# A change to a kernel

A Trainium2 kernel in raw Bass. Each change is traced through the code before it is run; then its result is given, and at the end why.

## The inputs

From the reference program:

~~~python
D_MODEL = 1024
BATCH = 1
SEQ = 512
DEPTH = 1
RWKV_HEAD_DIM = 64
RWKV_HEADS = D_MODEL // (2 * RWKV_HEAD_DIM)
RWKV_WIDTH = RWKV_HEADS * RWKV_HEAD_DIM
DECAY_LORA = 64
ICLR_LORA = 64
GATE_LORA = 128
GN_EPS = 64e-5
N_DIR = 2
DA_HEAD_DIM = 64
DA_HEADS = D_MODEL // (4 * DA_HEAD_DIM)
DA_V_DIM = 2 * DA_HEAD_DIM
DA_QK_WIDTH = DA_HEADS * 2 * DA_HEAD_DIM
DA_V_WIDTH = DA_HEADS * DA_V_DIM
SUBLN_EPS = 1e-5
Q_BLOCK = 128
ROPE_THETA = 500000.0
ROPE_DIM = DA_HEAD_DIM // 4
D_FF = 4 * D_MODEL
PLE_DIM = 256
N_BRANCH = 2
RMS_EPS = 1e-6
RWKV_COLS = 3 * RWKV_WIDTH + N_DIR * DECAY_LORA + N_DIR * ICLR_LORA + GATE_LORA
DA_COLS = 2 * DA_QK_WIDTH + DA_V_WIDTH
GATE_COLS = N_BRANCH * D_MODEL
IN_COLS = RWKV_COLS + DA_COLS + GATE_COLS
CTX_LEN = 256
GRID_W = 64
RET_HEADS = 4
RET_DK = 128
RET_DV = 128
RET_CHUNK = 128
RET_W = RET_HEADS * RET_DV
RET_SCALE = RET_DK ** -0.5
ATT_HEADS = 8
ATT_KV_HEADS = 2
ATT_GROUP = ATT_HEADS // ATT_KV_HEADS
ATT_HD = 64
EPS = 1e-6
def setup_inputs(seed=0):
    out = dict(first_inputs(seed))
    for name, value in second_inputs(seed + 1).items():
        if name != "x":
            out[name + "_2"] = value
    return out
def setup_inputs(seed=0):
    import zlib
    import numpy as np
    out = dict(_drawn_inputs(seed))
    spreads = {}
    factors = {'rwkv_w2': 8.0,
     'rwkv_a2': 7.043,
     'rwkv_k_k': 4.258,
     'rwkv_k_a': 3.56,
     'rwkv_ln_w': 4.355,
     'rwkv_ln_b': 8.0,
     'da_lk1': 5.232,
     'da_lq2': 5.833,
     'da_lk2': 8.0,
     'da_subln_w': 2.758,
     'norm_ple': 8.0,
     'c_ctx_2': 3.975,
     'norm1_g_2': 8.0,
     'norm2_g_2': 22.745,
     'ret_gn_g_2': 8.0,
     'q_norm_g_2': 8.0,
     'k_norm_g_2': 8.0,
     'final_norm_g_2': 7.596}
    for name, (base, spread) in spreads.items():
        noise = np.random.default_rng([zlib.crc32(name.encode()), seed]).standard_normal(out[name].shape)
        drawn = base * np.exp(spread * noise) if base else spread * noise
        out[name] = jnp.asarray(drawn.astype(out[name].dtype))
    for name, factor in factors.items():
        out[name] = (out[name] * factor).astype(out[name].dtype)
    return out
~~~

## The kernel

This version passes the check below. Parts that the changes do not touch are left out, as marked.

~~~python
from contextlib import ExitStack
import numpy as np
import concourse.bass as bass
from concourse import mybir
F32 = mybir.dt.float32
F32R = mybir.dt.float32r
ALU = mybir.AluOpType
ACT = mybir.ActivationFunctionType
AX_X = mybir.AxisListType.X
P = 128
D = 1024
T = 512
TC = 256
KT = D // P
# ... lines 15 to 21 left out
FF_GROUPS = 4
# ... lines 23 to 53 left out
def shape_constants():
# ... lines 55 to 67 left out
    before = [lambda row, col: row < col, lambda row, col: row > col]
# ... lines 69 to 71 left out
    for n in (1, 2, 4, 8, 16, 32):
        joined = (i[:, None] % 64 // (2 * n) == t64 // (2 * n)) & (i[:, None] % 64 // n != t64 // n)
# ... lines 74 to 90 left out
    row, col = (t // 64).astype(f), (t % 64).astype(f)
# ... lines 92 to 104 left out
STREAM = ([("w_da", n, 1, 8, True) for n in DA_ORDER] + [("w_rwkv", 12, 3, 8, True), ("w_rwkv", 0, 12, 8, True)]
# ... lines 106 to 118 left out
TILES = [(name, first + j, kt, split) for name, first, n, kt, split in STREAM for j in range(n)]
WEIGHTS = {name: (max(t for m, t, _, _ in TILES if m == name) + 1, kt) for name, _, kt, _ in TILES}
SBUF_END = 229344
RAW_SLOTS = 4
# ... lines 123 to 129 left out
class Job:
    def __init__(self, weight, moving, width=T, unit=None, bank=None):
        self.weight, self.moving, self.width, self.unit, self.bank = weight, moving, width, unit, bank
        self.key = weight if unit is None else (weight, unit)
        self.kt = TILES[weight][2] if unit is None else len(moving)
class Program:
    def __init__(self, nc, ctx, dram):
        self.nc, self.ctx, self.dram = nc, ctx, dram
        self.pair = [ctx.enter_context(nc.psum_tensor(f"pair{i}", [P, 1024], F32)) for i in range(4)]
        self.bank = [self.pair[i // 2][:, 512 * (i % 2):512 * (i % 2) + 512] for i in range(8)]
        raw_start = -(-(SBUF_END - nc.sbuf_bytes_remaining) // 32) * 32
        self.raw = self.tile("w_raw", [P, RAW_SLOTS, 1024])
        self.raw_low = nc.alloc_sbuf_tensor_at("w_raw_low", [P, RAW_SLOTS, 1024], F32R, offset=raw_start)
        self.raw_landed = [self.sem(f"raw_landed{i}") for i in range(RAW_SLOTS)]
        self.hi_made, self.lo_made = self.sem("w_hi_made"), self.sem("w_lo_made")
        self.job_done = self.sem("job_done")
        self.sum_squared, self.sum_added, self.sum_done, self.sum_log, self.sum_rstd, self.sum_hi, self.sum_lo = (
            self.sem("sum_" + k) for k in ("sq", "acc", "done", "log", "rstd", "hi", "lo"))
# ... lines 148 to 156 left out
        self.split_no = {}
        self.last_job = {}
    def sem(self, name):
        return self.ctx.enter_context(self.nc.semaphore(name))
# ... lines 161 to 165 left out
    def stage_sems_kept(self, prefix, names):
        return {k: self.sem(prefix + k) for k in names}
    def tile(self, name, shape, dtype=F32, ctx=None, side=None):
        return (ctx or self.ctx).enter_context(self.nc.sbuf_tensor(name, shape, dtype, side=side))
    def room(self, start, end):
        at = [self.room_start + int(1024 * start)]
        def tile(name, shape, dtype=F32):
            size = 4
            for n in shape[1:]:
                size *= n
            here = at[0]
            at[0] += -(-size // 32) * 32
            assert at[0] <= min(self.room_start + 1024 * end, SBUF_END), (name, at[0])
            return self.nc.alloc_sbuf_tensor_at(name, shape, dtype, offset=here)
        return tile
    def plan(self, jobs):
        self.first_job = self.jobs
        self.first_split = len(self.seq)
        for job in jobs:
            if job.key not in self.last_job:
# ... lines 186 to 188 left out
                if TILES[job.weight][3]:
# ... lines 190 to 196 left out
                    self.split_no[job.key] = len(self.seq)
# ... lines 198 to 200 left out
        n = 1 if key in self.units else 2
        before = [self.half_at[key] + i - 2 * SPLIT_SLOTS for i in range(n)]
        return max([self.last_job[self.half_user[h]] for h in before if h >= 0], default=0)
    def slot(self, key):
# ... lines 205 to 213 stand in the diff
            old = w - RAW_SLOTS
            if old >= 0 and TILES[old][3]:
                sp.wait_ge(self.lo_made, self.raw_free(old))
            elif old >= 0:
                sp.wait_ge(self.job_done, self.last_job[old])
            sp.dma_start(self.raw[:, w % RAW_SLOTS, 0:kt * P], self.dram[name][tile])\
                .then_inc(self.raw_landed[w % RAW_SLOTS], 16)
        self.streamed = max(self.streamed, min(until, len(TILES)))
    def landed(self, w):
        return self.raw_landed[w % RAW_SLOTS], 16 * (w // RAW_SLOTS + 1)
    def source(self, key):
# ... lines 225 to 229 left out
class Stage:
# ... lines 231 to 249 left out
    def late(self, n):
# ... lines 251 to 253 left out
def gemm_block(pr, hi, lo, stages, first_ahead=(), pe_after=nothing, act_after=nothing, dve_after=nothing, sp_after=nothing,
# ... lines 255 to 257 left out
    pr.plan([stage.jobs[n] for stage, n in order])
    first, first_split, splits, end = pr.first_job, pr.first_split, len(pr.seq) - pr.first_split, pr.taken
    behind()
    batches, at = [], 0
# ... lines 262 to 267 left out
    def bank(g):
        return job_of[g].bank if job_of[g].bank is not None else pr.bank[(first_bank + turns.index(g)) % BANKS]
# ... lines 270 to 277 left out
    with nc.Block() as block:
        @block.sync
        def _(sp):
# ... lines 281 to 288 left out
        def _(pe):
            pe_first(pe)
            for batch in batches:
# ... lines 292 to 300 left out
                for k, g in [(k, g) for i in range(len(pieces)) for g in batch for k in range(edges[i], edges[i + 1])]:
# ... lines 302 to 306 left out
                    slot, col = pr.slot(job.key)
# ... lines 308 to 319 left out
        def _(pool):
# ... lines 321 to 324 left out
        def _(act):
            split = split_before
            def cast():
                nonlocal split
                key = pr.seq[first_split + split]
                source, made = pr.source(key)
# ... lines 331 to 333 left out
                slot, col = pr.slot(key)
# ... lines 335 to 344 left out
        def _(dve):
            split = split_before
            def low():
                nonlocal split
                key = pr.seq[first_split + split]
                source, _ = pr.source(key)
                slot, col = pr.slot(key)
                cols = slice(col, col + source.shape[-1])
                dve.wait_ge(pr.hi_made, pr.split_no[key])
                nc.vector.tensor_tensor(lo[:, slot, cols], source, hi[:, slot, cols].bitcast(F32), ALU.subtract).then_inc(pr.lo_made, 1)
                split += 1
# ... lines 356 to 365 left out
class DiffAttention:
    def __init__(self, pr, Q, x, scratch, turned_room, out_hi, out_lo):
        self.pr, self.Q, self.out_hi, self.out_lo = pr, Q, out_hi, out_lo
# ... lines 369 to 372 left out
        self.probT, self.oT, self.small, self.lam = (
            scratch("da_" + k, shape) for k, shape in (("probT", [P, TB, T]), ("oT", [P, 4, T]), ("small", [P, 2, 8]), ("lam", [P, 8])))
# ... lines 375 to 379 left out
    def unit(self, slot):
# ... lines 381 to 388 left out
    def load(self, pool):
        nc, dram = self.pr.nc, self.pr.dram
# ... lines 391 to 403 left out
        pr, nc, s, Q = self.pr, self.pr.nc, self.s, self.Q
# ... lines 405 to 455 left out
        pr, nc, s = self.pr, self.pr.nc, self.s
# ... lines 457 to 498 left out
    def dve(self, dve, slot):
        pr, nc, s, Q, small = self.pr, self.pr.nc, self.s, self.Q, self.small
# ... lines 501 to 527 left out
        pr, nc, s = self.pr, self.pr.nc, self.s
# ... lines 529 to 554 left out
        self.pr, self.jobs, self.Q, self.beside, self.norm, self.x_in, self.consts_in, self.rstd = (
            pr, jobs, Q, beside, norm, x_in, consts_in, rstd)
# ... lines 557 to 610 left out
        self.pr, self.jobs, self.U, self.pad, self.beside, self.spill, self.rstd = pr, jobs, U, pad, beside, spill, rstd
        self.gates, self.activations = gates, activations
        self.scaled, self.own, self.added, self.zeroed = (pr.opening("shift_" + k) for k in ("scaled", "own", "added", "zeroed"))
# ... lines 614 to 618 left out
        pr, nc = self.pr, self.pr.nc
# ... lines 620 to 628 left out
    def add(self, dve, n):
        pr, nc, pad, t = self.pr, self.pr.nc, self.pad, RWKV_ORDER[n]
        U = self.U(t)
        dve.wait_ge(self.own, n + 1)
        nc.vector.scalar_tensor_tensor(U, pad[:, n % 2, 0:T], pr.param("mu_prev")(t), U, ALU.mult, ALU.add).then_inc(self.added, 1)
        dve.wait_ge(self.added, 2 * n + 1)
        nc.vector.scalar_tensor_tensor(U, pad[:, n % 2, 2:T + 2], pr.param("mu_next")(t), U, ALU.mult, ALU.add).then_inc(self.added, 1)
# ... lines 636 to 656 left out
    def __init__(self, pr, x, x_hi=None, x_lo=None, gain=None):
        self.pr, self.x, self.gain, self.x_hi, self.x_lo = pr, x, gain, x_hi, x_lo
        self.use, self.split = pr.sum_uses, pr.sum_splits
# ... lines 660 to 668 left out
        pr, nc, u = self.pr, self.pr.nc, self.use
# ... lines 670 to 681 left out
        pr = self.pr
# ... lines 683 to 685 left out
        one = pr.sum_sq[:, 0, :] if k == 1 else pr.sum_acc[:, :]
        pr.nc.vector.tensor_tensor(pr.sum_acc[:, :], one, pr.sum_sq[:, k % 2, :], ALU.add).then_inc(pr.sum_added, 1)
    def pool(self, pool):
        pr, nc, u = self.pr, self.pr.nc, self.use
# ... lines 690 to 701 left out
        pr, nc, u = self.pr, self.pr.nc, self.use
# ... lines 703 to 707 left out
        pr, nc, u = self.pr, self.pr.nc, self.use
# ... lines 709 to 711 left out
        pr, nc, u = self.pr, self.pr.nc, self.use
        act.wait_ge(pr.sum_done, u + 1)
        nc.scalar.activation(rstd, pr.bank[7], ACT.Ln, scale=1.0 / D, bias=pr.eps(0)).then_inc(pr.sum_log, 1)
    def finish_exp(self, act, rstd):
        pr, nc, u = self.pr, self.pr.nc, self.use
        act.wait_ge(pr.sum_log, u + 1)
        nc.scalar.activation(rstd, rstd, ACT.Exp, scale=-0.5).then_inc(pr.sum_rstd, 1)
# ... lines 719 to 728 left out
        self.pr, self.x, self.rstd, self.out_gain, self.first = pr, x, rstd, out_gain, first
# ... lines 730 to 732 left out
        self.squared, self.added, self.summed, self.log, self.made = (
            lambda n: (pr.sum_squared, KT * u + n), lambda n: (pr.sum_added, (KT - 2) * u + n), lambda n: (pr.sum_done, u + n),
            lambda n: (pr.sum_log, u + n), lambda n: (pr.sum_rstd, u + n))
# ... lines 736 to 743 left out
        pr, nc = self.pr, self.pr.nc
        k, half = self.steps[i]
# ... lines 746 to 757 left out
        pr, nc, cols = self.pr, self.pr.nc, self.cols(half)
# ... lines 759 to 763 left out
        pr, nc = self.pr, self.pr.nc
# ... lines 765 to 773 left out
        pr, nc, cols = self.pr, self.pr.nc, self.cols(half)
# ... lines 775 to 795 left out
        pr, nc, u = self.pr, self.pr.nc, self.use
# ... lines 797 to 799 left out
        x, hi, _ = self.parts(k)
        nc.scalar.activation(hi, x, ACT.Copy, scale=self.gain(k)).then_inc(pr.sum_hi, 1)
# ... lines 802 to 806 left out
        pr, nc = self.pr, self.pr.nc
# ... lines 808 to 817 left out
        self.pr, self.w, self.s = pr, pr.taken, len(pr.seq)
        cols, slot = slice(0, TILES[self.w][2] * P), pr.halves // 2 % SPLIT_SLOTS
        self.raw, self.hi, self.lo = pr.raw[:, self.w % RAW_SLOTS, cols], hi[:, slot, cols], lo[:, slot, cols]
    def high(self, act):
        act.wait_ge(*self.pr.landed(self.w))
        self.pr.nc.scalar.copy(self.hi, self.raw).then_inc(self.pr.hi_made, 1)
    def low(self, dve):
        dve.wait_ge(self.pr.hi_made, self.s + 1)
        self.pr.nc.vector.tensor_tensor(self.lo, self.raw, self.hi.bitcast(F32), ALU.subtract).then_inc(self.pr.lo_made, 1)
# ... lines 827 to 835 left out
        self.pr, self.first, self.parts, self.rstd, self.w_hi, self.staged, self.spill = pr, first, parts, rstd, w_hi, staged, spill
        self.hi_made, self.lo_made, self.out, self.stored = (pr.sem("gate_" + k) for k in ("hi", "lo", "out", "stored"))
# ... lines 838 to 848 left out
        at, pair = self.point_of[j] + 3, self.point_of[j] + 3 - self.start_of_pairs
# ... lines 850 to 858 left out
    def bank(self, j):
        return self.pr.bank[0 if j == 2 else 3]
    def pe(self, pe, point):
        pr, nc = self.pr, self.pr.nc
        for at in self.tiles[point]:
# ... lines 864 to 876 left out
    def high(self, act, j):
        pr = self.pr
        act.wait_ge(*pr.landed(self.first + j))
        if j >= 2:
            act.wait_ge(pr.job_done, pr.last_job[self.first + j - 2])
        pr.nc.scalar.copy(self.w_hi[:, j % 2, :], self.weight(j)).then_inc(self.hi_made, 1)
    def low(self, dve, j):
        dve.wait_ge(self.hi_made, j + 1)
        self.pr.nc.vector.tensor_tensor(self.weight_low(j), self.weight(j), self.w_hi[:, j % 2, :].bitcast(F32), ALU.subtract).then_inc(self.lo_made, 1)
    def act(self, act, point):
        pr = self.pr
# ... lines 888 to 891 left out
        pr = self.pr
# ... lines 893 to 1452 left out
                def added(p, d):
                    a = dirs[d][p % 2]
                    dve.wait_ge(s["li"], 4 * p + 2 * d + 1)
                    nc.vector.tensor_tensor(a["Lc"][:, :, :], a["Lc"][:, :, :], wide(c["ident64"]), ALU.add).then_inc(s["li"], 1)
# ... lines 1457 to 1590 left out
        self.pr, self.A, self.B, self.out_hi, self.out_lo = pr, A, B, out_hi, out_lo
# ... lines 1592 to 1596 left out
        self.small, self.qgain = room("at_small", [P, 4, 4]), spare[1]("at_qgain", [P, 1])
# ... lines 1598 to 1634 left out
        pr, nc, c, s = self.pr, self.pr.nc, self.pr.c, self.s
# ... lines 1636 to 1650 left out
        pr, nc, s = self.pr, self.pr.nc, self.s
# ... lines 1652 to 1664 left out
        pr, nc, s = self.pr, self.pr.nc, self.s
# ... lines 1666 to 1670 left out
        pr, nc, s = self.pr, self.pr.nc, self.s
# ... lines 1672 to 1694 left out
        pr, nc, s = self.pr, self.pr.nc, self.s
# ... lines 1696 to 1705 left out
        pr, nc, c, s = self.pr, self.pr.nc, self.pr.c, self.s
# ... lines 1707 to 1743 left out
        pr, nc, c, s = self.pr, self.pr.nc, self.pr.c, self.s
# ... lines 1745 to 1779 left out
        pr, nc, c, s = self.pr, self.pr.nc, self.pr.c, self.s
# ... lines 1781 to 1826 left out
        self.pr, self.V = pr, V
# ... lines 1828 to 1833 left out
        (self.rope_in, self.landed, self.rate, self.lg, self.cw_made, self.exp, self.made, self.sin, self.cos, self.roped, self.centring_made) = (
            pr.sem("decay_" + k) for k in ("rope_in", "in", "rate", "lg", "cw", "exp", "made", "sin", "cos", "roped", "centring"))
# ... lines 1836 to 1867 left out
        for half in range(2):
# ... lines 1869 to 1908 left out
def second_attention(pr, V, W, A, B, a_hi, a_lo, o, sq, decays, low, high, room, spare):
# ... lines 1910 to 1912 left out
    if True:
# ... lines 1914 to 1918 left out
        S = t("scores", [P, 2, TB, T])
# ... lines 1920 to 1924 left out
        if True:
# ... lines 1926 to 1998 left out
            def act_work(act, cast):
# ... lines 2000 to 2026 left out
                for h in range(H):
                    j = h - 1
                    for d in range(2):
                        if h:
                            act.wait_ge(s["o"], h)
                        nc.scalar.activation(dq[:, d, :], steps[:, d, :], ACT.Exp,
                                             scale=sm[:, 5, 4 * d + h:4 * d + h + 1]).then_inc(s["e2"], 1)
# ... lines 2034 to 2140 left out
        self.pr, self.U, self.u_gate, self.g2, self.rstd, self.y_hi, self.y_lo = pr, U, u_gate, g2, rstd, y_hi, y_lo
        self.first_out, self.summed, self.normed = (pr.passing("ro_" + k) for k in ("first_out", "summed", "normed"))
# ... lines 2143 to 2208 left out
class MergeDa(Stage):
# ... lines 2210 to 2241 left out
    def late(self, n):
        return n >= 3
class MergeRwkv(Stage):
# ... lines 2245 to 2259 left out
    def low(self, dve, n):
        dve.wait_ge(self.hi, n + 1)
        self.pr.nc.vector.tensor_tensor(self.m_lo[:, n, :], self.G[:, 8 + n, :], self.m_hi[:, n, :].bitcast(F32), ALU.subtract)\
            .then_inc(self.lo, 1)
# ... lines 2264 to 2276 left out
    def late(self, n):
# ... lines 2278 to 2321 left out
class Modulation:
# ... lines 2323 to 2336 left out
    def load(self, pool):
        for i in range(MOD_PARTS * KT):
            if i >= MOD_SLOTS:
                pool.wait_ge(self.added, self.used(i - MOD_SLOTS))
            pool.dma_start(self.w[:, i % MOD_SLOTS, :], self.pr.dram["w_mod"][i]).then_inc(self.landed[i % MOD_SLOTS], 16)
    def add(self, dve, n):
        nc, total = self.pr.nc, len(self.steps)
        for j in range(min(total, total * n // self.spread), min(total, total * (n + 1) // self.spread)):
            part, k, row = self.steps[j]
            i = KT * part + k
            acc, w, c = self.acc[:, row, :], self.w[:, i % MOD_SLOTS, :], self.cc[:, row, k:k + 1]
            dve.wait_ge(self.landed[i % MOD_SLOTS], 16 * (i // MOD_SLOTS + 1))
            combo = self.combos.index((part, row))
            if k == 0:
                if part:
                    dve.wait_ge(self.transposed, combo if part > 1 else row + 1)
                nc.vector.tensor_scalar(acc, w, c, None, ALU.mult).then_inc(self.added, 1)
            else:
                dve.wait_ge(self.added, j - (1 if part < 2 else 0))
                nc.vector.scalar_tensor_tensor(acc, w, c, acc, ALU.mult, ALU.add).then_inc(self.added, 1)
            if k == KT - 1:
                dve.wait_ge(self.added, j + 1)
                if combo:
                    dve.wait_ge(self.summed, combo)
                nc.vector.transpose(self.turned[:, :], acc).then_inc(self.transposed, 1)
                dve.wait_ge(self.transposed, combo + 1)
                nc.vector.tensor_reduce(self.sums[:, combo, :], self.turned[:, :].rearrange("p (b i) -> p b i", i=32), AX_X, ALU.add)\
                    .then_inc(self.summed, 1)
    def begin(self, dve):
        self.pr.nc.vector.tensor_reduce(self.select[:, :], self.pr.c["ident"].rearrange("p (a j) -> p j a", j=32), AX_X, ALU.add)\
            .then_inc(self.made, 1)
    def reduce(self, pe, combo):
        pe.wait_ge(self.summed, combo + 1)
        pe.wait_ge(self.made, 1)
        part, row = self.combos[combo]
# ... lines 2372 to 2377 left out
    def finish(self, dve):
# ... lines 2379 to 2385 left out
        for i, (row, part, gain) in enumerate(((0, 1, "norm1"), (1, 1, "norm1"), (0, 4, "norm2"))):
            nc.vector.scalar_tensor_tensor(pr.gains[:, i, :], pr.mod[:, row, KT * part:KT * (part + 1)], 1.0,
# ... lines 2388 to 2390 left out
        nc.vector.tensor_tensor(pr.gains[:, 4, :], pr.param_cols("norm_final"), pr.param_cols("norm_final"), ALU.mult)\
            .then_inc(self.made, 1)
        dve.wait_ge(self.made, 8)
        nc.vector.tensor_scalar_add(pr.gains[:, 4, :], pr.gains[:, 4, :], RMS_EPS).then_inc(self.made, 1)
# ... lines 2395 to 2402 stand in the diff
        x_hi, x_lo = parts
        early, late = slice(0, TC), slice(TC, T)
        quarter = lambda k, cols: [(x_hi[:, k + i, cols], x_lo[:, k + i, cols]) for i in range(KT // 2)]
        self.moving = {"b11": quarter(0, early), "b21": quarter(KT // 2, early), "b22": quarter(KT // 2, late)}
# ... lines 2407 to 2414 stand in the diff
    def job(self, w, Q, i):
        pr = self.pr
        source, moving, bank = self.UNITS[i]
# ... lines 2418 to 2428 stand in the diff
        return Q // 4 + self.first
    def parts(self, Q):
        return (self.ff.relu, self.ff.sq)[Q % 2]
    def quarters(self, Q):
# ... lines 2433 to 2459 stand in the diff
            self.pr.nc.scalar.activation(part, part, ACT.Square).then_inc(self.squared, 1)
    def high(self, act, Q, t):
        ff, g = self.ff, self.group(Q)
        act.wait_ge(self.squared, 2 * Q + 1 + t)
        if g >= 2:
            act.wait_ge(self.pr.job_done, ff.first_done + ff.last_down[g - 2])
# ... lines 2466 to 2473 stand in the diff
            dve.wait_ge(self.copied, Q + 1)
            if Q == 0:
                dve.wait_ge(ff.sq_made, KT * self.first)
            else:
# ... lines 2478 to 2489 stand in the diff
            nc.vector.tensor_tensor(c[:, 1:3, :], both, c[:, 1:3, :], ALU.add).then_inc(self.joined, 1)
    def low(self, dve, Q, t):
        ff, g = self.ff, self.group(Q)
# ... lines 2493 to 2521 stand in the diff
    def __init__(self, pr, name, x, moving, f_hi, f_lo, relu, sq, norm, gate=None, modulation=None, mod_from=None, of=None, beside=None):
        self.beside, self.early = beside, nothing
        self.pr, self.x, self.f_hi, self.f_lo, self.relu, self.sq = pr, x, f_hi, f_lo, relu, sq
        self.norm, self.gate, self.modulation, self.mod_from, self.of = norm, gate, modulation, mod_from, of
        self.relu_made, self.sq_made, self.hi, self.lo, self.added = (pr.sem(f"{name}_{k}") for k in ("relu", "sq", "hi", "lo", "added"))
        order = self.order = [(kind, g, j, half) for i, (kind, g) in enumerate(ff_order()) for j in range(8)
                              for half in ((0, 1) if i == 0 and j < self.halved else (None,))
                              if not (self.paired and kind == "up" and g >= self.paired.first)]
# ... lines 2530 to 2535 left out
        weights = [(kind, g, j) for kind, g in ff_order() for j in range(8)]
# ... lines 2537 to 2545 left out
        self.last_down = {g: max(n for n, (k, gg, _, _) in enumerate(order) if k == "down" and gg == g) for g in range(FF_GROUPS)}
        self.due = []
        if modulation is not None:
            for part, row in modulation.combos:
                step = modulation.steps.index((part, KT - 1, row))
                n = min(m for m in range(len(order)) if len(modulation.steps) * (m + 1) // modulation.spread > step)
                self.due.append(n + 4)
    def cols(self, half):
        return slice(0, T) if half is None else slice(TC * half, TC * half + TC)
    def before(self, pe, n):
        kind, g, j, i = self.order[n]
        if kind == "pair":
            self.paired.before(pe, self.paired.number(g, j), i)
        if kind == "down" and j == 0:
            pe.wait_ge(self.lo, 8 * (g + 1))
        if n == 1 and self.of is not None:
            self.of.pe(pe)
# ... lines 2563 to 2570 left out
    def act(self, act, n, bank, done):
        nc = self.pr.nc
        kind, g, j, half = self.order[n]
# ... lines 2574 to 2596 left out
    def dve(self, dve, n, bank, done):
        nc, x = self.pr.nc, self.x
        kind, g, j, half = self.order[n]
# ... lines 2600 to 2645 left out
    def low(self, dve, u, g, j):
        dve.wait_ge(self.hi, u + 1)
        self.pr.nc.vector.tensor_tensor(self.f_lo[:, g % 2, j, :], self.sq[:, u % 2, :], self.f_hi[:, g % 2, j, :].bitcast(F32), ALU.subtract)\
            .then_inc(self.lo, 1)
# ... lines 2650 to 2703 left out
class Ple(Stage):
# ... lines 2705 to 2793 left out
    def late(self, n):
        return n % 2 == 1 and n > 1
class SecondIn(Stage):
    FIRST = 3
# ... lines 2798 to 2831 left out
    def act(self, act, n, bank, done):
# ... lines 2833 to 2842 left out
        if 0 <= k < KT:
# ... lines 2844 to 2847 left out
            nc.scalar.activation(pr.sum_sq[:, k % 2, :], self.x[:, k, :], ACT.Square).then_inc(self.sq, 1)
        if n == self.FACTOR:
            act.wait_ge(self.rms, 1)
            nc.scalar.activation(self.factor[:, 1, :], pr.bank[6], ACT.Ln, scale=1.0 / D, bias=pr.eps(0)).then_inc(self.rms_log, 1)
            act.wait_ge(self.rms_log, 1)
            nc.scalar.activation(self.factor[:, 1, :], self.factor[:, 1, :], ACT.Exp, scale=-0.5).then_inc(self.rms_made, 1)
# ... lines 2854 to 2857 left out
        nc.scalar.activation(dest, bank[:, 0:dest.shape[-1]], ACT.Copy, scale=self.scales(tile)).then_inc(self.out, 1)
    def dve(self, dve, n, bank, done):
        pr, nc = self.pr, self.pr.nc
        if n == 0:
            dve.wait_ge(self.made, 1)
            for k in range(KT + 1):
# ... lines 2864 to 2868 left out
                if k:
                    dve.wait_ge(self.hi, k)
                    nc.vector.scalar_tensor_tensor(self.a_lo[:, k - 1, :], self.y[:, (k - 1) % 4, :], pr.mod[:, 0, k - 1:k],
                                                   self.a_hi[:, k - 1, :].bitcast(F32), ALU.add, ALU.subtract).then_inc(self.lo, 1)
        k = n - self.SQUARES
        if 1 <= k < KT:
# ... lines 2875 to 2877 left out
            one = pr.sum_sq[:, 0, :] if k == 1 else pr.sum_acc[:, :]
            nc.vector.tensor_tensor(pr.sum_acc[:, :], one, pr.sum_sq[:, k % 2, :], ALU.add).then_inc(self.sq_added, 1)
# ... lines 2880 to 2887 left out
class SecondUp(FeedForward):
    RAW = 3
# ... lines 2890 to 2893 left out
    def __init__(self, pr, name, x, x_hi, x_lo, y, before_sum, shifted, differences, shift_step, paired, *args, **kwargs):
        self.halved = self.RAW
        self.differences, self.shift_step = differences, shift_step
        (self.turned_raw, self.turned_shift, self.turned_high, self.turned_low) = (
            pr.sem(f"{name}_turned_{k}") for k in ("raw", "shift", "hi", "lo"))
        self.turned_hi, self.turned_lo, sums, copy = paired
        low = lambda n: (self.turned_low, n)
        self.paired = PairedUps(pr, name, 2, (x_hi, x_lo), self.turned_hi, self.turned_lo, sums, copy,
                                {"t1": low(1), "t2": low(5), "t3": low(9), "t4": low(10)})
        self.paired.ff = self
        super().__init__(pr, name, x, split_parts(x_hi, x_lo, KT), *args, **kwargs)
        self.x_hi, self.x_lo, self.y, self.sum_before, self.shifted = x_hi, x_lo, y, before_sum, shifted
        self.y_made, self.y_hi, self.y_lo, self.half_out, self.shift_out, self.shift_in = (
            pr.sem(f"{name}_{k}") for k in ("y", "y_hi", "y_lo", "half", "shift", "shift_in"))
        for n in range(2 * self.RAW):
            half, width = self.order[n][3], TC + (2 if n % 2 == 0 else 0)
            self.jobs[n] = Job(self.jobs[n].weight, [(before_sum.x_hi[:, k, half, 0:width], before_sum.x_lo[:, k, half, 0:width])
                                                     for k in range(KT)], width)
    def turned_at(self, n):
# ... lines 2913 to 2936 stand in the diff
    def turned_dve(self, dve, t):
        nc, shift, hi = self.pr.nc, self.turned_shifts(t), self.turned_hi[t][:, :, :].bitcast(F32)
        made = (0, 1, 5, 9)[t]
        if shift is None:
            dve.wait_ge(self.turned_high, made + 1)
# ... lines 2942 to 2948 stand in the diff
                                           ALU.add, ALU.subtract).then_inc(self.turned_low, 1)
    def batches(self):
        first = 2 * self.RAW
# ... lines 2952 to 2971 left out
    def act(self, act, n, bank, done):
# ... lines 2973 to 2983 left out
        if n in self.SQUARED:
# ... lines 2985 to 2987 left out
            nc.scalar.activation(self.relu[:, u % 2, :], self.relu[:, u % 2, :], ACT.Relu, bias=self.shifted[:, u:u + 1]).then_inc(self.shift_in, 1)
# ... lines 2989 to 2992 left out
    def dve(self, dve, n, bank, done):
# ... lines 2994 to 2996 left out
        for k in self.SCALED.get(n, ()) + ((KT,) if n == 4 else ()):
# ... lines 2998 to 3000 left out
            if k:
                dve.wait_ge(self.y_hi, k)
                nc.vector.scalar_tensor_tensor(self.x_lo[:, k - 1, :], self.y[(k - 1) // 4][:, (k - 1) % 4, :], pr.mod[:, 0, 23 + k:24 + k],
# ... lines 3004 to 3010 stand in the diff
            at = self.turned_at(n)
            if at is not None and at >= self.TURNED:
                self.turned_dve(dve, at - self.TURNED)
# ... lines 3014 to 3022 left out
        if half == 0:
            nc.vector.tensor_copy(self.shifted[:, u:u + 1], bank[:, TC:TC + 1]).then_inc(self.shift_out, 1)
# ... lines 3025 to 3028 left out
def bass_two_blocks(nc, dram, out):
    with ExitStack() as ctx:
        pr = Program(nc, ctx, dram)
        stored = pr.sem("out_stored")
# ... lines 3033 to 3044 left out
        pr.mod = pr.tile("mod", [P, 2, 48])
# ... lines 3046 to 3051 left out
        pr.sum_sq, pair = pr.tile("norm_sq", [P, 2, T]), pr.tile("norm_pair", [P, 2, T])
# ... lines 3053 to 3065 left out
        with ExitStack() as in_scope:
# ... lines 3067 to 3124 left out
            def landed(sp):
                sp.wait_ge(spilled, 48)
                sp.wait_ge(lora_in, 16)
# ... lines 3128 to 3165 left out
        f_hi, f_lo = room("ff1_f_hi", [P, 2, KT, T], F32R), room("ff1_f_lo", [P, 2, KT, T], F32R)
# ... lines 3167 to 3203 left out
        out2 = SecondOut(pr, "out2", x, split_parts(a_hi, a_lo, KT), norm2, gate=lambda n: pr.mod[:, 0, 16 + n:17 + n],
# ... lines 3205 to 3207 left out
        relu, sq = room("ff2_relu", [P, 2, T]), room("ff2_sq", [P, 2, T])
        f_hi, f_lo = room("ff2_f_hi", [P, 2, KT, T], F32R), room("ff2_f_lo", [P, 2, KT, T], F32R)
        half = KT // 2
        turned_y = [pr.room(at, at + 8)(f"ff2_y{i}", [P, half, T]) for i, at in enumerate((129, 154))]
# ... lines 3212 to 3222 stand in the diff
            for k in range(KT):
                norm_out.scale(dve, k, 1)
        def store(sp):
            for half in range(2):
# ... lines 3227 to 3280 left out
def kernel(**inputs):
# ... lines 3282 to 3285 left out
    dram = {k: nc.dram_tensor(f"in_{k}", v.shape, F32, kind="ExternalInput").ap() for k, v in arrays.items()}
# ... lines 3287 to 3290 left out
~~~

## The check

Each version is built for the chip and then run in the instruction-level simulator with its race detector on. The run must end, and the outputs must be finite and agree with the reference within bounds. A version can fail by a data race, a semaphore race, a deadlock, NaN or inf, wrong values, a read of memory that it has not written, or a refusal by the build. The simulator fills memory that was never written with NaN and refuses most reads of bytes that still belong to an earlier tile.

## Change 1, to the kernel above

~~~diff
--- before.py
+++ after.py
@@ -205,9 +205,10 @@
         at = self.half_at[key] % (2 * SPLIT_SLOTS)
         return at // 2, 512 * (at % 2)
     def raw_free(self, w):
-        if (w, 5) in self.split_no:
-            return self.split_no[w, 5]
-        return self.split_no[(w - 1, 6) if (w - 1, 6) in self.split_no else w]
+        if (w, PairedUps.LAST_OF_FIRST) in self.split_no:
+            return self.split_no[w, PairedUps.LAST_OF_FIRST]
+        last = (w - 1, PairedUps.LAST_OF_SECOND)
+        return self.split_no[last if last in self.split_no else w]
     def stream(self, sp, until):
         for w in range(self.streamed, min(until, len(TILES))):
             name, tile, kt, split = TILES[w]
@@ -2395,8 +2396,9 @@
     def ready(self, engine):
         engine.wait_ge(self.made, 9)
 class PairedUps:
-    UNITS = (("a11", "b11", "y0"), ("s2", "t2", "x1"), ("a12", "b21", "x0"), ("s3", "t3", "w0"), ("s1", "t1", "y1"), ("s4", "b22", "z0"), ("a22", "t4", "z1"))
-    FIRST, JOIN, NEXT, SPREAD, LAST = 0, 2, 3, 4, 6
+    UNITS = (("s1", "t1", "y"), ("a11", "b11", "w0"), ("a12", "b21", "x0"), ("s2", "t2", "x1"), ("s3", "t3", "w1"), ("a22", "t4", "z1"), ("s4", "b22", "z0"))
+    COPY, JOIN, SPREAD, LAST = 1, 3, 4, 6
+    LAST_OF_FIRST, LAST_OF_SECOND = 2, 5
     def __init__(self, pr, name, first, parts, turned_hi, turned_lo, sums, copy, turned_ready):
         self.first = first
         self.pr, self.sums, self.copy, self.turned_ready = pr, sums, copy, turned_ready
@@ -2407,8 +2409,8 @@
         for t in range(4):
             self.moving[f"t{t + 1}"] = [(turned_hi[t][:, i, :], turned_lo[t][:, i, :]) for i in range(KT // 2)]
         self.pairs = []
-        self.summed, self.copied, self.joined, self.positive, self.squared = (
-            pr.sem(f"{name}_{k}") for k in ("w_sum", "copied", "joined", "positive", "squared"))
+        self.chain, self.third = ([pr.sem(f"{name}_{k}{i}") for i in range(2)] for k in ("w_chain", "w_third"))
+        self.copied, self.joined, self.positive, self.squared = (pr.sem(f"{name}_{k}") for k in ("copied", "joined", "positive", "squared"))
     def bank(self, name):
         col = TC * int(name[1])
         return self.pr.bank[4 + "wxyz".index(name[0])][:, col:col + TC]
@@ -2418,11 +2420,13 @@
         if i == 0:
             self.pairs.append(w)
         first, second = pr.raw[:, w % RAW_SLOTS, :], pr.raw[:, (w + 1) % RAW_SLOTS, :]
+        added = lambda n: (self.chain[Q % 2], 16 * (4 * (Q // 2) + n))
+        total = self.sums[Q % 2]
         raw = {"a11": (first[:, 0:512], pr.landed(w)), "a12": (first[:, 512:1024], pr.landed(w)), "a22": (second[:, 512:1024], pr.landed(w + 1)),
-               "s1": (self.sums[0], (self.summed, 4 * Q + 1)), "s2": (self.sums[1], (self.summed, 4 * Q + 2)),
-               "s3": (second[:, 0:512], (self.summed, 4 * Q + 3)), "s4": (self.sums[2], (self.summed, 4 * Q + 4))}
+               "s1": (total, added(2)), "s2": (total, added(3)), "s4": (total, added(4)),
+               "s3": (second[:, 0:512], (self.third[Q % 2], 16 * (Q // 2 + 1)))}
         pr.units[w, i] = raw[source]
-        return Job(w, self.moving[moving], TC, unit=i, bank=self.bank(bank))
+        return Job(w, self.moving[moving], TC, unit=i, bank=self.bank(f"y{Q % 2}" if bank == "y" else bank))
     def number(self, g, q):
         return 4 * (g - self.first) + q
     def group(self, Q):
@@ -2433,27 +2437,29 @@
         return self.parts(Q).rearrange("p a (b t) -> p (a b) t", b=2)
     def before(self, pe, Q, i):
         bank = self.UNITS[i][2]
-        if bank == "y1":
+        if bank == "w1":
             pe.wait_ge(self.copied, Q + 1)
-        elif Q and bank in ("w0", "x1", "y0", "z0"):
-            pe.wait_ge(self.joined, 4 * (Q - 1) + {"w0": 2, "x1": 1, "y0": 3, "z0": 4}[bank])
+        elif bank == "y" and Q > 1:
+            pe.wait_ge(self.joined, 4 * (Q - 2) + 3)
+        elif bank in ("w0", "x0", "z1") and Q:
+            pe.wait_ge(self.joined, 4 * (Q - 1) + {"w0": 2, "x0": 1, "z1": 4}[bank])
         if Q == 0 and self.UNITS[i][1] in self.turned_ready:
             pe.wait_ge(*self.turned_ready[self.UNITS[i][1]])
     def act(self, act, Q, i, bank, done):
-        if i == self.FIRST:
+        if i == self.COPY:
             if Q:
                 act.wait_ge(self.joined, 4 * (Q - 1) + 1)
             act.wait_ge(self.pr.job_done, done)
             self.pr.nc.scalar.copy(self.copy, bank).then_inc(self.copied, 1)
-        if i == 1 and Q % 4:
+        if i == 2 and Q % 4:
             self.positives(act, Q - 1)
-        if i in (3, 4) and Q % 4:
-            self.high(act, Q - 1, i - 3)
+        if i in (4, 5) and Q % 4:
+            self.high(act, Q - 1, i - 4)
     def positives(self, act, Q):
         act.wait_ge(self.joined, 4 * Q + 4)
         for t in range(2):
             part = self.parts(Q)[:, t, :]
-            self.pr.nc.scalar.activation(part, part, ACT.Relu).then_inc(self.positive, 1)
+            self.pr.nc.scalar.activation(part, part, ACT.Relu, scale=(1.0, -1.0)[t]).then_inc(self.positive, 1)
         for t in range(2):
             part = self.parts(Q)[:, t, :]
             act.wait_ge(self.positive, 2 * Q + 1 + t)
@@ -2466,8 +2472,8 @@
         self.pr.nc.scalar.copy(ff.f_hi[:, g % 2, 2 * (Q % 4) + t, :], self.parts(Q)[:, t, :]).then_inc(ff.hi, 1)
     def dve(self, dve, Q, i, bank, done):
         nc, ff = self.pr.nc, self.ff
-        if i in (4, 5) and Q % 4:
-            self.low(dve, Q - 1, i - 4)
+        if i in (5, 6) and Q % 4:
+            self.low(dve, Q - 1, i - 5)
         dve.wait_ge(self.pr.job_done, done)
         c = self.quarters(Q)
         if i == self.JOIN:
@@ -2478,12 +2484,12 @@
                 dve.wait_ge(ff.lo, KT * self.first + 2 * (Q - 1))
             both = self.pr.bank[5].rearrange("p (b t) -> p b t", b=2)
             nc.vector.tensor_tensor(c[:, 0:2, :], both, self.copy.unsqueeze(1).to_broadcast([P, 2, TC]), ALU.add).then_inc(self.joined, 1)
-        if i == self.NEXT:
+        if i == self.SPREAD:
             dve.wait_ge(self.joined, 4 * Q + 1)
             nc.vector.tensor_tensor(c[:, 2, :], bank, c[:, 1, :], ALU.add).then_inc(self.joined, 1)
-        if i == self.SPREAD:
             dve.wait_ge(self.joined, 4 * Q + 2)
-            nc.vector.tensor_tensor(c[:, 1:4:2, :], bank.unsqueeze(1).to_broadcast([P, 2, TC]), c[:, 1:3, :], ALU.add).then_inc(self.joined, 1)
+            fifth = self.bank(f"y{Q % 2}")
+            nc.vector.tensor_tensor(c[:, 1:4:2, :], fifth.unsqueeze(1).to_broadcast([P, 2, TC]), c[:, 1:3, :], ALU.add).then_inc(self.joined, 1)
         if i == self.LAST:
             dve.wait_ge(self.joined, 4 * Q + 3)
             both = self.pr.bank[7].rearrange("p (b t) -> p b t", b=2)
@@ -2493,29 +2499,40 @@
         dve.wait_ge(ff.hi, KT * self.first + 2 * Q + t + 1)
         self.pr.nc.vector.tensor_tensor(ff.f_lo[:, g % 2, 2 * (Q % 4) + t, :], self.parts(Q)[:, t, :],
                                         ff.f_hi[:, g % 2, 2 * (Q % 4) + t, :].bitcast(F32), ALU.subtract).then_inc(ff.lo, 1)
-    def weights(self, pool, Q):
-        pr, nc, w = self.pr, self.pr.nc, self.pairs[Q]
-        s1, s2, s4 = self.sums
-        first, second = pr.raw[:, w % RAW_SLOTS, :], pr.raw[:, (w + 1) % RAW_SLOTS, :]
-        a11, a12, a21, a22 = first[:, 0:512], first[:, 512:1024], second[:, 0:512], second[:, 512:1024]
-        source = [source for source, _, _ in self.UNITS]
-        def split(name):
-            if Q:
-                pool.wait_ge(pr.lo_made, pr.split_no[self.pairs[Q - 1], source.index(name)])
-        pool.wait_ge(*pr.landed(w))
-        pool.wait_ge(*pr.landed(w + 1))
-        split("s1")
-        nc.gpsimd.tensor_tensor(s1, a21, a22, ALU.add).then_inc(self.summed, 1)
-        pool.wait_ge(self.summed, 4 * Q + 1)
-        split("s2")
-        nc.gpsimd.tensor_tensor(s2, s1, a11, ALU.subtract).then_inc(self.summed, 1)
-        nc.gpsimd.tensor_tensor(a21, a11, a21, ALU.subtract).then_inc(self.summed, 1)
-        pool.wait_ge(self.summed, 4 * Q + 2)
-        split("s4")
-        nc.gpsimd.tensor_tensor(s4, a12, s2, ALU.subtract).then_inc(self.summed, 1)
+    def quarter(self, Q, name):
+        w = self.pairs[Q] + int(name[1]) - 1
+        matrix, tile, _, _ = TILES[w]
+        at = 512 * (int(name[2]) - 1)
+        return self.pr.dram[matrix][tile][:, at:at + 512]
+    def split(self, pool, Q, name):
+        if Q >= 0:
+            source = [source for source, _, _ in self.UNITS].index(name)
+            pool.wait_ge(self.pr.lo_made, self.pr.split_no[self.pairs[Q], source])
+    def begin(self, pool, Q):
+        self.split(pool, Q - 2, "s4")
+        pool.dma_start(self.sums[Q % 2], self.quarter(Q, "a21")).then_inc(self.chain[Q % 2], 16)
+    def add(self, pool, Q, n, name):
+        pool.wait_ge(self.chain[Q % 2], 16 * (4 * (Q // 2) + n))
+        pool.dma_start(self.sums[Q % 2], self.quarter(Q, name), accum_op=ALU.add).then_inc(self.chain[Q % 2], 16)
+    def third_sum(self, pool, Q):
+        w = self.pairs[Q] + 1
+        pool.wait_ge(*self.pr.landed(w))
+        pool.dma_start(self.pr.raw[:, w % RAW_SLOTS, 0:512], self.quarter(Q, "a11"), accum_op=ALU.add).then_inc(self.third[Q % 2], 16)
     def pool(self, pool):
         for Q in range(len(self.pairs)):
-            self.weights(pool, Q)
+            if Q % 4 == 0:
+                self.begin(pool, Q)
+                self.add(pool, Q, 1, "a22")
+                self.third_sum(pool, Q)
+            self.split(pool, Q, "s1")
+            self.add(pool, Q, 2, "a11")
+            if Q % 4 < 3:
+                self.begin(pool, Q + 1)
+            self.split(pool, Q, "s2")
+            self.add(pool, Q, 3, "a12")
+            if Q % 4 < 3:
+                self.add(pool, Q + 1, 1, "a22")
+                self.third_sum(pool, Q + 1)
 class FeedForward(Stage):
     halved = 0
     paired = None
@@ -2913,24 +2930,28 @@
         kind, g, j, _ = self.order[n]
         return j if (kind, g) == ("down", self.paired.first - 2) and j < self.TURNED + 4 else None
     def difference(self, dve, t):
-        nc, y, d, h = self.pr.nc, self.y, self.differences, KT // 2
+        nc, y, d = self.pr.nc, self.y, self.differences
         early, late = slice(0, TC), slice(TC, T)
-        one, other = ((y[0][:, :, late], y[0][:, :, early]), (y[1][:, :, late], d[0][:, :, :]), (y[1][:, :, late], y[0][:, :, late]),
-                      (y[1][:, :, early], d[1][:, :, :]))[t]
         if t in (1, 3):
             dve.wait_ge(self.turned_raw, t)
         if t == 0:
             dve.wait_ge(self.y_made, KT)
-        nc.vector.tensor_tensor(d[t][:, :, :], one, other, ALU.subtract).then_inc(self.turned_raw, 1)
+        if t in (0, 2):
+            one, other = ((y[0][:, :, early], y[0][:, :, late]), (y[1][:, :, late], y[0][:, :, late]))[t // 2]
+            nc.vector.tensor_tensor(d[t][:, :, :], one, other, ALU.subtract).then_inc(self.turned_raw, 1)
+        else:
+            other = y[1][:, :, late if t == 1 else early]
+            nc.vector.scalar_tensor_tensor(d[t][:, :, :], d[t - 1 if t == 1 else 1][:, :, :], -1.0, other, ALU.mult, ALU.subtract)\
+                .then_inc(self.turned_raw, 1)
     def turned_shifts(self, t):
-        return {1: self.pr.mod[:, 0, 28:32], 2: self.shift_step}.get(t)
+        return {1: self.shift_step[:, 4:8], 2: self.shift_step[:, 0:4]}.get(t)
     def turned_act(self, act, t):
         nc, shift = self.pr.nc, self.turned_shifts(t)
         act.wait_ge(self.turned_raw, 4)
         if shift is None:
             nc.scalar.copy(self.turned_hi[t][:, :, :], self.differences[t][:, :, :]).then_inc(self.turned_high, 1)
             return
-        act.wait_ge(self.turned_shift, 1)
+        act.wait_ge(self.turned_shift, 2)
         for i in range(KT // 2):
             nc.scalar.activation(self.turned_hi[t][:, i, :], self.differences[t][:, i, :], ACT.Identity, bias=shift[:, i:i + 1])\
                 .then_inc(self.turned_high, 1)
@@ -2942,7 +2963,7 @@
             nc.vector.tensor_tensor(self.turned_lo[t][:, :, :], self.differences[t][:, :, :], hi, ALU.subtract)\
                 .then_inc(self.turned_low, 1)
             return
-        dve.wait_ge(self.turned_shift, 1)
+        dve.wait_ge(self.turned_shift, 2)
         for i in range(KT // 2):
             dve.wait_ge(self.turned_high, made + i + 1)
             nc.vector.scalar_tensor_tensor(self.turned_lo[t][:, i, :], self.differences[t][:, i, :], shift[:, i:i + 1], hi[:, i, :],
@@ -3004,7 +3025,8 @@
                                                self.x_hi[:, k - 1, :].bitcast(F32), ALU.add, ALU.subtract).then_inc(self.y_lo, 1)
         if n == 0:
             half = pr.mod[:, 0, 24:32]
-            nc.vector.tensor_tensor(self.shift_step, half[:, 4:8], half[:, 0:4], ALU.subtract).then_inc(self.turned_shift, 1)
+            nc.vector.tensor_tensor(self.shift_step[:, 0:4], half[:, 4:8], half[:, 0:4], ALU.subtract).then_inc(self.turned_shift, 1)
+            nc.vector.tensor_scalar(self.shift_step[:, 4:8], half[:, 4:8], -1.0, None, ALU.mult).then_inc(self.turned_shift, 1)
         if n >= 2 * self.RAW:
             if n in self.LOW:
                 self.low(dve, self.LOW[n], 0, self.LOW[n])
@@ -3212,11 +3234,11 @@
         turned_hi = [pr.room(at, at + 4)(f"ff2_turned_hi{t}", [P, half, TC], F32R) for t, at in enumerate((129, 133, 154, 158))]
         differences, turned_lo = ([pr.room(137 + 4 * t, 141 + 4 * t)(f"ff2_{k}{t}", [P, half, TC], dtype) for t in range(4)]
                                   for k, dtype in (("difference", F32), ("turned_lo", F32R)))
-        sums = (pr.sum_sq[:, 0, :], pr.sum_sq[:, 1, :], pr.room(162, 164)("ff2_w_sum", [P, T])[:, :])
-        small = pr.room(153.25, 154)("ff2_shift", [P, SecondUp.RAW + 4 + 1])
+        sums = (pr.sum_sq[:, 0, :], pr.sum_sq[:, 1, :])
+        small = pr.room(153.25, 154)("ff2_shift", [P, SecondUp.RAW + 8 + 1])
         copy = pr.room(0, 16)("ff2_copy", [P, KT, T])[:, 0, TC:T]
         ff2 = SecondUp(pr, "ff2", x, a_hi, a_lo, turned_y, norm2, small[:, 0:SecondUp.RAW], differences,
-                       small[:, SecondUp.RAW:SecondUp.RAW + 4], (turned_hi, turned_lo, sums, copy), f_hi, f_lo,
+                       small[:, SecondUp.RAW:SecondUp.RAW + 8], (turned_hi, turned_lo, sums, copy), f_hi, f_lo,
                        relu, sq, norm_out, gate=lambda n: pr.mod[:, 0, 40 + n:41 + n])
         pr.taken = out2.jobs[0].weight
         def last_scale(dve):
~~~

### Trace

1. Hunks in order.
- `raw_free`: now uses units 2 and 5, `LAST_OF_FIRST` and `LAST_OF_SECOND`.
- `UNITS`: new order s1→y, a11→w0, a12→x0, s2→x1, s3→w1, a22→z1, s4→z0. COPY is 1, JOIN 3, SPREAD 4, LAST 6.
- Semaphores: `summed` becomes `chain[2]` and `third[2]`. `sums` shrinks to the two halves of `pr.sum_sq`.
- `job`: the y product goes to `f"y{Q % 2}"`, the two halves of bank 6.
- `before`, `act`, `dve`: waits and positions move; ReLU takes scale -1 for t=1.
- Pool: additions become DMAs with `accum_op`.
- `difference`, `turned_shifts`: signs change, and `shift_step` has eight columns.
- Allocations: a third sum is dropped and `ff2_shift` becomes 12 columns.

2. Is the raw slot freed too early? Tile w holds a11 (unit 1) and a12 (unit 2), so its last split is 2. Tile w+1 holds s3 (unit 4) and a22 (unit 5), so its last split is 5. `begin` takes a21 from DRAM rather than from the raw slot. The two constants match.

3. Do the signs work? S1=a21+a22, S2=S1+a11, S3=a11+a21, S4=S2+a12. The old algorithm, applied to a second row negated, has s1=-S1, s2=-S2, s3=S3, s4=S4 and a22 negated. The moving operands t1, t2 and t4 must therefore flip.
- New d0 = b11-b12 = -t1.
- New d1 = -d0-b22 = t1-b22 = -t2.
- d2 = b22-b12, unchanged.
- New d3 = -d1-b21 = t2-b21, the negative of the old b21-t2.

Output rows c2 and c3 are then negated, and `scale=(1.0, -1.0)[t]` restores them. No host change is needed.

4. Shifts: -t2 needs minus half[4:8], which is `shift_step[:, 4:8]`; t3 needs half[4:8]-half[0:4], which is columns 0:4. In -t4 the shift cancels. Both readers wait for `turned_shift` 2. The small tile takes 48 bytes, rounded to 64, inside 768. d1 is read after `turned_raw` 1 and again after 3, so these reads are covered.

5. Output assembly: JOIN gives c0=x0+copy and c1=x1+copy. SPREAD gives c2=w1+c1, waits for joined 4Q+2, then c1+=y and c3=y+c2. LAST adds z0 to c1 and z1 to c2. One PSUM operand per instruction is legal for VectorE. The y product (unit 0) is complete once unit 4 is. Values agree.

6. Chain counts. Q=0: begin gives 16, a22 32, a11 48, a12 64. s1 waits for 32, s2 for 48, s4 for 64. Q=1 has its own semaphore. Q=2 starts from 64, and its begin first waits for the low split of s4 of Q=0. Q=7 has base 16·12=192 and ends at 256. Each accumulate waits for the previous increment and for the low split of the old value, which comes after its high split. The Trainium skill's DMA page requires a completion wait between accumulates on the same bytes, and it is here. Accumulation is issued from GpSimd, as that page requires.

7. `third`: Q waits for 16·(Q//2+1). The DMA of Q+2 waits for `landed(w+1)`. With consecutive pairs that reload of the slot waits for an a22 split, which follows s3's split, so the increments are ordered. Can the pool hang? `begin(Q+1)` waits for s4 of Q-1, before Q in split order. `third_sum(Q+1)` needs slots freed by pair Q-1. No cycle shows in the printed lines.

8. Does the first `begin` start too early? The old `weights` opened with `pool.wait_ge(*pr.landed(w))`, for a tile far down the stream. Now `begin(pool, 0)` calls `self.split(pool, -2, "s4")`, which skips its wait, and writes `pr.sum_sq[:, 0, :]` by DMA. The norms square into that buffer (`activation(pr.sum_sq[:, k % 2, :], ...)` in one printed stage) and DVE reads it for `sum_acc`. Whether norm2 still uses it in this block, or the caller of `paired.pool` waits first, lies in lines left out. This remains a possible data race.

9. Bank by bank.
- w (bank 4): w0 waits for joined 4(Q-1)+2, the read of w1. w1 waits for `copied` Q+1, the ScalarE read of w0.
- x (bank 5): x0 waits for joined 4(Q-1)+1, and x1 follows with no read between.
- z (bank 7): z1 waits for joined 4(Q-1)+4, and z0 follows.

These are guarded by whole bank: w1 and w0 are disjoint columns, yet the wait exists.

10. y (bank 6): `elif bank == "y" and Q > 1: pe.wait_ge(self.joined, 4 * (Q - 2) + 3)`. For Q=1 there is no wait at all. TensorE writes columns 256:512 of bank 6 in unit 0 of Q=1. The reader of Q=0 is `fifth = self.bank(f"y{Q % 2}")`, columns 0:256 of bank 6, the third `joined` increment, issued by DVE at unit 4. For Q=2 the wait is for joined 3 (Q=0's read), while Q=1's read makes joined 7. For Q=7 it waits for 23, and Q=6's read makes 27. The old code waited `4 * (Q - 1) + 3` for y0. So the immediately preceding read of the same bank is never waited for.

11. Could something else order them? PE runs units 5 and 6 of Q-1 in between; z1 waits only for joined 4(Q-2)+4, and z0 has no wait in `before`. Unit 0 of Q also needs the low split of s1(Q), made by DVE. If that split stood after SPREAD of Q-1 in DVE order, it would order the pair. Unit 0 is three jobs after unit 4, so a split lead of three or more puts it before. The lead is in left-out lines. The pool gives no help: s1(Q) depends on low splits of s4(Q-2), s1(Q-1) and s2(Q-1), none after SPREAD of Q-1. The PSUM page says TensorE writing and VectorE reading one bank and quadrant collide even at disjoint columns, so the halves do not protect.

12. Weighing. The algebra, counts and slot releases hold. Two places lack an order in the printed lines: bank 6, where the write of y(Q) is not held behind the read of y(Q-1), and the unguarded first DMA into `sum_sq`. Both would be reported as a data race. Only an unseen split position and an unseen caller's wait could save them. The forecast is a race, most likely the bank conflict on bank 6, with a pass as the alternative.

Verdict before the run: it fails with a data race (chance of passing: 42 in 100).

### Result

The version failed with a data race.

~~~text
RaceCondition: Single-core race (core 0)
WRITE(norm_sq) without proper synchronization with prior op READ(norm_sq) which is Pool instruction #116, but this WRITE is only synchronized with Pool instructions through #115. The current op is SDMA packets on SWDGE queue 0 (qPoolDynamic) engines 0,1,2,3,4,5,6,7,8,9,10,11,12,13,14,15 (#72 on engine 0).
Prior Instruction I-16084 :  PL TensorTensor wait:S[sum_acc]>=23 out=[dt.float32@norm_pair_set:[[1024, 128], [1, 512]]] in=[dt.float32@norm_pair_set:[[1024, 128], [1, 512]], dt.float32@norm_sq_set:[[1024, 128], [1, 512]]] op=AluOpType.add  update:S[sum_acc]++1
Current Instruction I-16085 :  PL DMACopy out=[dt.float32@norm_sq_set:[[1024, 128], [1, 512]]] in=[dt.float32@in_w_ff1_2_set+2228224:[[1024, 128], [1, 512]]] queue=qPoolDynamic mode=Copy oob_is_err=True cce_op=AluOpType.bypass single_packet=False ant_dge_precooked=False  update:S[ff2_w_chain0]+=16
~~~

## Trying a fix

Step 8 found it. I-16085 is `begin(pool, 0)`, the unguarded copy into `norm_sq`; I-16084 is the norm's Pool addition reading those bytes. That addition waits for `sum_acc` 23 and raises it to 24, a completion `begin` never awaits; only instruction #115 is covered.

~~~diff
--- before.py
+++ after.py
@@ -2520,4 +2520,5 @@
         pool.dma_start(self.pr.raw[:, w % RAW_SLOTS, 0:512], self.quarter(Q, "a11"), accum_op=ALU.add).then_inc(self.third[Q % 2], 16)
     def pool(self, pool):
+        pool.wait_ge(self.pr.sum_added, 24)
         for Q in range(len(self.pairs)):
             if Q % 4 == 0:
~~~

The wait for 24 holds the first copy until Pool instruction #116 has completed. Later Pool DMAs into the other half follow that wait too, so the earlier addition there is also covered. No deadlock is expected, because the addition precedes the wait in Pool order. The remaining risk is bank 6, where y(Q) is not visibly held behind the read of y(Q-1); likely split order may cover it. Chance of passing: 66 in 100.

The patched version failed with a data race.

~~~text
PsumBankConflict: PSUM bank conflict (core 0): PE WRITE(pair3) and the earlier DVE READ(pair3) both use PSUM bank 6, partitions 0-31, and nothing orders them: the earlier instruction is DVE instruction #1422 and engine PE is only synchronized with DVE instructions through #1417. Two engines may not access one 2048-byte PSUM bank within the same 32-partition quadrant at the same time, reads included and whether or not their bytes overlap (here partitions 0-127 on DVE and 0-127 on PE): the bank is one single-ported RAM per partition and the hardware does not arbitrate. On trn2 the NEFF runs to completion and NRT reports TRAINIUM_NC_ERROR_TYPE_PSUM_COLLISION (NRT_EXEC_COMPLETED_WITH_ERR, code 1004), a colliding read can return corrupted data and a colliding Activation or DVE write is mostly dropped; measured for every pairing of a PE write, an Activation read or write and a DVE read or write in one block, clean across quadrants and across banks. Order the two with a semaphore wait, or put them on different banks. (neuron-cc's scheduler fences such pairs, in a pass concourse does not run
~~~

### A second try, on top of the first

The first fault is gone; one it hid now shows. The message, cut after the compiler remark, puts PE's write and DVE read #1422 in bank 6 (`pair3`), with PE synchronized only through #1417. Most likely these are y(Q) and the read of `fifth` for Q-1. That read raises `joined` to 4(Q-1)+3, but the change lets unit 0 wait only for 4(Q-2)+3, and for nothing at Q=1. At Q=1 the count 3 is never awaited; at Q=2 it waits for 3 while the latest read makes 7. Alternating column halves does not separate accesses to one bank. While y stays in bank 6, the repair must hold each y write behind the immediately preceding bank read. Banks 4, 5 and 7 already have such waits. Moving y elsewhere would disturb those.

~~~diff
--- before.py
+++ after.py
@@ -2440,6 +2440,6 @@
         if bank == "w1":
             pe.wait_ge(self.copied, Q + 1)
-        elif bank == "y" and Q > 1:
-            pe.wait_ge(self.joined, 4 * (Q - 2) + 3)
+        elif bank == "y" and Q:
+            pe.wait_ge(self.joined, 4 * (Q - 1) + 3)
         elif bank in ("w0", "x0", "z1") and Q:
             pe.wait_ge(self.joined, 4 * (Q - 1) + {"w0": 2, "x0": 1, "z1": 4}[bank])
~~~

Q=1 now waits for 3, Q=2 for 7 and Q=7 for 27, each the completed bank-6 read of its predecessor. The version before the change held unit 0 behind the same `joined` count, produced after unit 4 too, so a new deadlock is unlikely. What remains is a third hidden fault in the Pool accumulation chain or in left-out split order; the counts recounted from the printed lines favour a pass. Chance of passing: 80 in 100.

The patched version passed the check.

The pass confirms both waits together; the patched version was not run on a chip. Ordering y(Q) behind the read for Q-1 cures the conflict and gives up their overlap, so alternating `f"y{Q % 2}"` no longer buys any. The literal 24 must follow the number of earlier norm additions. "Moving y elsewhere would disturb those" holds only for banks 4, 5 and 7 of eight. Try 2's match of #1422 with `fifth` rested on left-out lines.

## Why change 1 failed

Two rules decide the case. A write must be synchronised with the prior read of the same bytes, as the first message says. In the kernel before the change the first write of that buffer by `PairedUps` was a Pool compute instruction, `nc.gpsimd.tensor_tensor(s1, a21, a22, ALU.add)`, on the reader's own queue and behind `landed` waits; the DMA is issued from that queue, but its packets write outside it, and the `landed` waits are gone. The Trainium skill's GPSIMD page adds that completion does not hold back the next Pool instruction, so other cores may still be reading. Whether a chip would put weights into the norm's squares is not shown (not run).

The second rule is on the skill's PSUM page: two engines on one bank and quadrant must be ordered, even at disjoint columns. Before the change, y0 waited for `4 * (Q - 1) + 3`, the last read of bank 6.

The trace in hindsight. The forecast of a data race was right. Step 8 named the fault reported first: the skipped wait and the DMA into `pr.sum_sq[:, 0, :]`. It named DVE and ScalarE users, while the message's reader is a Pool TensorTensor, and it rested on left-out lines.

Step 12 misjudged which fault would be reported first: "most likely the bank conflict on bank 6". Both places it listed were real. Steps 10 and 11 are borne out by the second run, which reported bank 6, so no split position ordered the pair.

Step 6 is false in "Each accumulate waits for the previous increment and for the low split of the old value". `add` with n=1 waits for the chain alone, and `third_sum` only for `landed`; the split waits stand before n=2 and n=3.

Step 4 is false in "d1 is read after `turned_raw` 1". In `difference`, the operand read after `turned_raw` 1 is `d[t - 1]`, which is d0, and d1 is written there; d1 is first read after `turned_raw` 3. The reads are still covered.

To carry over. When a Pool compute write into a reused buffer becomes a DMA issued from GpSimd, look for waits that order it after the completion of every earlier reader, above all for the first trips whose guard is skipped by an index test. When a product alternates between two halves of one PSUM bank, its write still has to be ordered after the latest read of that bank by another engine in the same quadrant, by a wait of its own or by other waits.
